# A change to a kernel

A Trainium2 kernel in Tile. Each change is traced through the code before it is run; then its result is given, and at the end why.

## The inputs

From the reference program:

~~~python
D_MODEL = 1024
BATCH = 1
SEQ = 256
DEPTH = 1
N_MEM = 256
EPS = 1e-6
GLA_HEADS = 4
GLA_DK = D_MODEL // 16
GLA_DV = D_MODEL // 8
GLA_RANK = 16
GLA_GATE_NORMALIZER = 16.0
GLA_CHUNK = 64
MOBA_HEADS = 4
MOBA_DH = D_MODEL // 16
MOBA_BLOCK = 256
MOBA_TOPK = 3
MOBA_QBLOCK = 128
MEM_HEADS = 4
MEM_DH = D_MODEL // 16
GLA_QK_W = GLA_HEADS * GLA_DK
GLA_V_W = GLA_HEADS * GLA_DV
MOBA_W = MOBA_HEADS * MOBA_DH
MEM_W = MEM_HEADS * MEM_DH
D_MIX = GLA_V_W + MOBA_W + MEM_W
IN_SPLITS = (GLA_QK_W, GLA_QK_W, GLA_V_W, GLA_V_W, GLA_RANK, MOBA_W, MOBA_W, MOBA_W, MEM_W)
D_IN = sum(IN_SPLITS)
N_GROUPS = 4
EXPERTS_PER_GROUP = 8
N_EXPERTS = N_GROUPS * EXPERTS_PER_GROUP
MOE_TOPK = 2
MOE_FF = D_MODEL // 2
MOE_BLOCK = 128
kernel_name = 'hymba_gla_moba_mem_hmoe_layer'
_drawn_inputs = setup_inputs
def setup_inputs(seed: int = 0) -> dict:
    key = jax.random.key(seed)
    ks = jax.random.split(key, 24)
    L = DEPTH
    def nrm(k, shape, fan_in):
        return jax.random.normal(k, shape, jnp.float32) * fan_in ** -0.5
    def gain(k, shape):
        return 1.0 + 0.02 * jax.random.normal(k, shape, jnp.float32)
    return {
        'x': jax.random.normal(ks[0], (BATCH, SEQ, D_MODEL), jnp.float32),
        'mem': jax.random.normal(ks[1], (BATCH, N_MEM, D_MODEL), jnp.float32),
        'attn_norm_g': gain(ks[2], (L, D_MODEL)),
        'mem_norm_g': gain(ks[3], (L, D_MODEL)),
        'w_in': nrm(ks[4], (L, D_MODEL, D_IN), D_MODEL),
        'w_gla_gk': nrm(ks[5], (L, GLA_RANK, GLA_QK_W), GLA_RANK),
        'b_gla_gk': 0.1 * jax.random.normal(ks[6], (L, GLA_QK_W), jnp.float32),
        'gla_out_norm_g': gain(ks[7], (L, GLA_DV)),
        'moba_q_norm_g': gain(ks[8], (L, MOBA_DH)),
        'moba_k_norm_g': gain(ks[9], (L, MOBA_DH)),
        'w_mem_kv': nrm(ks[10], (L, D_MODEL, 2 * MEM_W), D_MODEL),
        'mem_q_norm_g': gain(ks[11], (L, MEM_DH)),
        'mem_k_norm_g': gain(ks[12], (L, MEM_DH)),
        'w_out': nrm(ks[13], (L, D_MIX, D_MODEL), D_MIX),
        'ffn_norm_g': gain(ks[14], (L, D_MODEL)),
        'w_router_group': nrm(ks[15], (L, D_MODEL, N_GROUPS), D_MODEL),
        'b_router_group': 0.01 * jax.random.normal(ks[16], (L, N_GROUPS), jnp.float32),
        'w_router_expert': nrm(ks[17], (L, N_GROUPS, D_MODEL, EXPERTS_PER_GROUP), D_MODEL),
        'b_router_expert': 0.01 * jax.random.normal(ks[18], (L, N_GROUPS, EXPERTS_PER_GROUP), jnp.float32),
        'w_gate': nrm(ks[19], (L, N_EXPERTS, D_MODEL, MOE_FF), D_MODEL),
        'w_up': nrm(ks[20], (L, N_EXPERTS, D_MODEL, MOE_FF), D_MODEL),
        'w_down': nrm(ks[21], (L, N_EXPERTS, MOE_FF, D_MODEL), MOE_FF),
    }
def setup_inputs(seed=0):
    import zlib
    import numpy as np
    out = dict(_drawn_inputs(seed))
    spreads = {}
    factors = {'mem_norm_g': 8.0,
     'gla_out_norm_g': 25.131,
     'moba_q_norm_g': 29.929,
     'moba_k_norm_g': 29.432,
     'mem_q_norm_g': 8.0,
     'mem_k_norm_g': 8.0,
     'b_router_group': 62.178,
     'b_router_expert': 25.006,
     'b_gla_gk': 2.903,
     'ffn_norm_g': 8.0}
    for name, (base, spread) in spreads.items():
        noise = np.random.default_rng([zlib.crc32(name.encode()), seed]).standard_normal(out[name].shape)
        drawn = base * np.exp(spread * noise) if base else spread * noise
        out[name] = jnp.asarray(drawn.astype(out[name].dtype))
    for name, factor in factors.items():
        out[name] = (out[name] * factor).astype(out[name].dtype)
    return out
~~~

## The kernel

This version passes the check below. Parts that the changes do not touch are left out, as marked.

~~~python
from contextlib import ExitStack
import numpy as np
import concourse.bass as bass
import concourse.tile as tile
from concourse import mybir
from concourse.masks import make_identity
F32 = mybir.dt.float32
F32R = mybir.dt.float32r
BF16 = mybir.dt.bfloat16
I32 = mybir.dt.int32
U32 = mybir.dt.uint32
AF = mybir.ActivationFunctionType
# ... lines 13 to 15 left out
P = 128
T = 256
NT = T // P
D = 1024
KD = D // P
FF = 512
KF = FF // P
NE = 32
EB = 4
C = 32
NB = NE // EB
# ... lines 27 to 32 stand in the diff
SLOPES = [2.0 ** (-8.0 * (h + 1) / H4) for h in range(H4)]
ATTN_CHUNKS = [(name, h) for name in ("mb", "qk", "e", "v", "r", "kv") for h in range(2)] + [("o", h) for h in range(4)]
def moe_chunks():
    out = []
    for b in range(NB):
        out += [((b, kind, c, h), (2, 2, FF)) for c in range(4) for kind in "gu" for h in range(2)]
        if b < NB - 1:
            out += [((b, "d", c, h), (2, D)) for c in range(KF) for h in range(2)]
# ... lines 41 to 44 left out
class InOrder:
    def __init__(self, tc, engine):
        self.tc, self.engine, self.prev = tc, engine, None
    def __getattr__(self, name):
        def call(*args, **kwargs):
            if self.prev is None:
                r = getattr(self.engine, name)(*args, **kwargs)
            else:
                with self.tc.issue_after(self.prev):
                    r = getattr(self.engine, name)(*args, **kwargs)
# ... lines 55 to 64 stand in the diff
        keep = ctx.enter_context(tc.tile_pool(name="keep", bufs=1))
        ring = ctx.enter_context(tc.tile_pool(name="ring", bufs=RING))
        psum = ctx.enter_context(tc.tile_pool(name="psum", bufs=1, space=PSUM))
        fctx = ctx.enter_context(ExitStack())
        work4 = fctx.enter_context(tc.tile_pool(name="work4", bufs=2))
        work = fctx.enter_context(tc.tile_pool(name="work", bufs=3))
        small = fctx.enter_context(tc.tile_pool(name="small", bufs=2))
        fconst = fctx.enter_context(tc.tile_pool(name="fconst", bufs=1))
        stage = fctx.enter_context(tc.tile_pool(name="stage", bufs=3))
        load = nc.sync.dma_start
        pe, dve, act, pool = (InOrder(tc, e) for e in (nc.tensor, nc.vector, nc.scalar, nc.gpsimd))
        def bank(tag, name):
            return psum.tile([P, 512], F32, tag=tag, name=name, bufs=4 if tag == "mm" else 2)
        def bank4(tag, name):
            return bank(tag, name).rearrange("p (a b) -> p a b", a=4)
        def slot(name, dtype=F32):
            return ring.tile([P, 2048], dtype, tag="chunk", name=name)
        def chunk(src, name, shape, v=None):
            v = slot(name) if v is None else v
            load(out=v, in_=src)
            if len(shape) == 2:
                v = v.rearrange("p (a b) -> p a b", a=shape[0])
# ... lines 87 to 168 stand in the diff
        cur = keep.tile([P, 1], F32, name="cur")
        rss = keep.tile([P, NT], F32, name="rss")
        lg = keep.tile([P, NT, 40], F32, name="lg")
        x2_i = x2.rearrange("p t (q i) -> p t i q", i=KD)
        dec = fconst.tile([P, 8], F32, name="dec")
        def rstd_of(ss, n, width, name, r=None):
            ms = small.tile([P, n], F32, name="ms_" + name, tag="ms")
            dve.tensor_scalar(ms, ss, 1.0 / width, EPS, op0=ALU.mult, op1=ALU.add)
            if r is None:
                r = small.tile([P, n], F32, name="rs_" + name, tag="rs", bufs=4)
            pool.tensor_tensor(r, ms, mhalf[:, 0:n], op=ALU.pow)
            return r
        def split(src, hi, lo):
            act.copy(hi, src)
            dve.tensor_tensor(lo, src, hi.bitcast(F32), op=ALU.subtract)
        PASSES = ((0, 0), (1, 0), (0, 1))
        r_x = fconst.tile([P, NT], F32, name="r_x")
        r_mem = fconst.tile([P, NT], F32, name="r_mem")
        def norm(src, r, name):
            junk = work.tile([P, D], BF16, name="junk_" + name, tag="w2")
# ... lines 189 to 199 stand in the diff
            ss = small.tile([P, n], F32, name="ss_" + name, tag="ss")
            dve.tensor_reduce(ss, qn.rearrange("p (a b) -> p a b", b=64), axis=AX.X, op=ALU.add)
            r = rstd_of(ss, n, 64, name)
            yield
            dve.scalar_tensor_tensor(qn.rearrange("p (a b) -> p a b", b=64), ps.rearrange("p (a b) -> p a b", b=64),
                                     rx, r.unsqueeze(2).to_broadcast([P, n, 64]), op0=ALU.mult, op1=ALU.mult)
            yield qn
        def heads_T(qn, t, n, g0, dst, name):
            pt = bank4("tr", f"ptn_{name}{t}")
            for j in range(n // 2):
                pe.transpose(pt[:, j], qn[:, P * j:P * j + P], ident)
            a = n // 4
            dve.tensor_tensor(dst[:, :, P * t:P * t + P].rearrange("p (a b) c -> p a b c", a=a),
                              pt[:, 0:n // 2].rearrange("p (a b) c -> p a b c", a=a),
                              g_qk[:, g0:g0 + a].unsqueeze(2).unsqueeze(3).to_broadcast([P, a, 2, P]), op=ALU.mult)
        def scores(qT, kT, t, n, name):
            ps = [bank("at", f"ps_{name}{par}").rearrange("p (a b) -> p a b", a=2)[:, :, 0:n] for par in range(2)]
# ... lines 217 to 243 left out
        def softmax_T(ex, n, name):
            pT = keep.tile([P, NT, H4, P], F32, name="pT_" + name, tag="xg")
            for jb in range(n // P):
                pt = bank4("tr", f"ptp_{name}{jb}")
# ... lines 248 to 261 left out
        def iota(dst, pattern, base=0, cm=0):
# ... lines 263 to 267 left out
        rel = sh1[:, 2048 - T:2048]
        amask = sh1[:, 1536:1664].bitcast(I32)
        def constants(what):
            if what == "wl":
                pool.memset(wl.bitcast(F32), 0.0)
            elif what == "cmask":
                pool.memset(cmask, 1.0)
                pool.memset(cmask.rearrange("p (a b) -> p a b", b=64)[:, :, 0:1], 0.0)
            elif what == "rel":
                iota(rel, [[-1, T]], base=P, cm=1)
                pool.affine_select(out=rel, in_=rel, pattern=[[-1, T]], base=P, channel_multiplier=1,
                                   compare_op=ALU.is_ge, fill=BIG * 1e3)
            elif what == "amask":
                pool.memset(amask, 1)
                pool.affine_select(out=amask, in_=amask, pattern=[[1, P]], base=0, channel_multiplier=-1,
                                   compare_op=ALU.is_ge, fill=0)
                pool.memset(amask[0:64, 64:128], 0)
        state = {}
        def more_constants():
            state["iota_s"] = iota(const.tile([P, C], F32, name="iota_s"), [[1, C]], base=1)
            state["iota_e"] = iota(const.tile([P, NE], F32, name="iota_e"), [[1, NE]])
            state["iota_g"] = iota(const.tile([P, NE], F32, name="iota_g"), [[1, 4], [0, 8]])
            ltri = state["ltri"] = const.tile([P, P], BF16, name="ltri")
            pool.memset(ltri, 1.0)
            pool.affine_select(out=ltri, in_=ltri, pattern=[[1, P]], base=-1, channel_multiplier=-1,
# ... lines 293 to 300 stand in the diff
        def zero_st(c):
            for par in range(2):
# ... lines 303 to 317 stand in the diff
                passed[name, n] = 0
            passed[name, n] += 1
            return banks[name, n], passed[name, n] == 1, passed[name, n] == KD
        def mm(name, n, t):
            wp = weights[name, n]
            if name == "o":
                src = [mix[n // 4 % 2][:, a, n % 4, P * t:P * t + P] for a in range(2)]
                ps, first, last = sums(f"o{t}", n // 8)
            else:
                src = [(memT if name == "kv" else hT)[a][:, n, P * t:P * t + P] for a in range(2)]
                ps, first, last = sums(name, t)
            if name == "qk":
                for m in range(2):
                    for k, (a, b) in enumerate(PASSES):
                        c = 2 * P * t + P * m
                        pe.matmul(ps[:, T * m:T * m + T], wp[b][:, c:c + P], hT[a][:, n],
                                  start=(first and k == 0 and m == 0), stop=(last and k == 2), skip_group_check=True)
                return
            for k, (a, b) in enumerate(PASSES):
                pe.matmul(ps, src[a], wp[b], start=(first and k == 0), stop=(last and k == 2))
# ... lines 338 to 352 left out
        aT = [sg0[:, 512 * n:512 * n + 512].rearrange("p (a b) -> p a b", a=4) for n in (3, 2)]
        on = [sh1[:, 512 * t:512 * t + 512] for t in range(NT)]
# ... lines 355 to 360 left out
        def mb_norm(t):
            go(f"mbn{t}", head_norm, banks["mb", t], r_x[:, t:t + 1], 8, f"mb{t}")
        def mb_T(t):
            heads_T(state[f"mbn{t}"], t, 8, 0, mbT, "mb")
        def mb_scores(t):
            state[f"mbs{t}"] = scores(mbT[:, 0:2], mbT[:, 2:4], t, P * t + P, f"mb{t}")
        def mb_soft(t):
            n = P * t + P
            go(f"mbe{t}", softmax, state[f"mbs{t}"], n, f"mb{t}", rel[:, T - n:T])
        def mb_softT(t):
            state[f"mbP{t}"] = softmax_T(state[f"mbe{t}"], P * t + P, f"mb{t}")
        def mb_out(t):
# ... lines 373 to 390 stand in the diff
            else:
                pt = bank("at", "pt_rx")[:, 0:T]
                for t in range(NT):
                    pe.matmul(pt[:, P * t:P * t + P], rb[:, t], ident, start=True, stop=True)
                act.copy(rxT, pt)
        def e_out(t):
            if f"mqn{t}" not in running:
                act.activation(vb[:, t], banks["e", t][:, 0:256], AF.Copy, scale=r_x[:, t:t + 1])
            go(f"mqn{t}", head_norm, banks["e", t][:, 256:512], r_x[:, t:t + 1], 4, f"mq{t}")
        def mq_T(t):
            heads_T(state[f"mqn{t}"], t, 4, 2, mqT, "mq")
        def kv_out(t):
            if f"mkn{t}" not in running:
                act.activation(mv[:, t], banks["kv", t][:, 256:512], AF.Copy, scale=r_mem[:, t:t + 1])
            go(f"mkn{t}", head_norm, banks["kv", t][:, 0:256], r_mem[:, t:t + 1], 4, f"mk{t}")
        def mk_T(t):
            heads_T(state[f"mkn{t}"], t, 4, 3, mkT, "mk")
        def mm_scores(t):
            state[f"mms{t}"] = scores(mqT, mkT, t, T, f"mm{t}")
        def mm_soft(t):
            go(f"mme{t}", softmax, state[f"mms{t}"], T, f"mm{t}")
        def mm_softT(t):
            state[f"mmP{t}"] = softmax_T(state[f"mme{t}"], T, f"mm{t}")
# ... lines 414 to 420 stand in the diff
            for i in range(KD):
                for a in range(2):
                    pe.matmul(plr, wl[:, i], hT[a][:, i], start=(i == 0 and a == 0), stop=(i == KD - 1 and a == 1))
            state["lrT"] = work.tile([48, T], F32, name="lrT", tag="w2")
            dve.tensor_tensor(state["lrT"], plr[0:48], rxT[0:48], op=ALU.mult)
        def gate_in():
            pz = bank("at", "pz").rearrange("p (a b) -> p a b", a=2)
            for pr in range(2):
                pe.matmul(pz[:, pr], wgk[:, P * pr:P * pr + P], state["lrT"], start=True, stop=True)
            for pr in range(2):
                act.activation(zabs[:, pr], pz[:, pr], AF.Abs, bias=bgk[:, pr:pr + 1])
            for pr in range(2):
                dve.tensor_scalar(gl[:, pr], pz[:, pr], bgk[:, pr:pr + 1], 0.0, op0=ALU.add, op1=ALU.min)
        def gate_exp():
            act.activation(zabs, zabs, AF.Exp, scale=-1.0)
        def gate_log():
            act.activation(zabs, zabs, AF.Ln, bias=1.0)
            dve.tensor_tensor(gl, gl, zabs, op=ALU.subtract)
# ... lines 439 to 446 left out
        def gate_scale(n):
            e = (e1, e2, e3)[n]
            pool.tensor_tensor(e, e, rxT.unsqueeze(1).to_broadcast([P, 2, T]), op=ALU.mult)
        def chunk_decay():
            dve.tensor_copy(dec, e1.rearrange("p a (c b) -> p (a c) b", b=64)[:, :, 63])
        def decayed():
# ... lines 453 to 456 left out
        def ke_T():
            pt = bank4("tr", "pt_ke")
# ... lines 459 to 462 left out
        def masked():
            for par in range(2):
                dve.copy_predicated(aT[par], amask.unsqueeze(1).to_broadcast([P, 4, P]), state["pa"][par])
        def inside():
# ... lines 467 to 473 left out
        def v_out(t):
            act.activation(vg[:, t], banks["v", t], AF.Copy, scale=r_x[:, t:t + 1])
        def states(part):
# ... lines 477 to 500 left out
        def gla_out(t):
# ... lines 502 to 512 left out
        def gla_norm(t):
# ... lines 514 to 516 left out
            sq = work.tile([P, 512], F32, name=f"sq_g{t}", tag="w2")
# ... lines 518 to 526 left out
        def r_out(t):
            rs = state[f"rs{t}"] = work.tile([P, 512], F32, name=f"rs{t}", tag="w2")
            act.activation(rs, banks["r", t], AF.Silu, scale=r_x[:, t:t + 1])
        def gla_T(t):
            pt = bank4("tr", f"pt_g{t}")
            for h in range(H4):
                pe.transpose(pt[:, h], on[t][:, P * h:P * h + P], ident)
            hi, lo = (mix[0][:, n, :, P * t:P * t + P] for n in range(2))
            act.activation(hi, pt, AF.Copy, scale=gno)
            dve.scalar_tensor_tensor(lo, pt, gno, hi.bitcast(F32), op0=ALU.mult, op1=ALU.subtract)
        def router_weights():
            dve.tensor_tensor(wr, wr, gfn.unsqueeze(1).unsqueeze(3).to_broadcast([P, 5, KD, 8]), op=ALU.mult)
        ssh = small.tile([P, NT, 2], F32, name="ssh", bufs=1)
        xT = {}
        def add(t, half):
            xs = x2[:, t, 512 * half:512 * half + 512]
            dve.tensor_tensor(xs, xs, banks[f"o{t}", half], op=ALU.add)
        def square(t, half):
# ... lines 545 to 551 stand in the diff
            (act.copy, dve.tensor_copy)[v](xT[t, q], pt)
        def rstd(t):
            ss = small.tile([P, 1], F32, name=f"ss2_{t}", tag="ss")
            dve.tensor_tensor(ss, ssh[:, t, 0:1], ssh[:, t, 1:2], op=ALU.add)
            rstd_of(ss, 1, D, f"f{t}", rss[:, t:t + 1])
        pls = []
        def logits(t, q):
            if q == 0:
                pls.append(bank("at", f"pl{t}")[:, 0:40])
            for i in range(4):
# ... lines 562 to 615 stand in the diff
            f(*args)
        iota_s, iota_e, iota_g, ltri, ones = (state[k] for k in ("iota_s", "iota_e", "iota_g", "ltri", "ones"))
        fctx.close()
        route = ctx.enter_context(tc.tile_pool(name="route", bufs=1))
        oh_pool = ctx.enter_context(tc.tile_pool(name="oh", bufs=1))
        ex = ctx.enter_context(tc.tile_pool(name="ex", bufs=2))
        late = ctx.enter_context(tc.tile_pool(name="late", bufs=LATE))
        posm = route.tile([P, NT, NE], F32, name="posm")
        gates = route.tile([P, NT, NE], F32, name="gates")
# ... lines 625 to 628 left out
        tot = route.tile([P, NE], F32, name="tot")
        def sm_tile(shape, name, dtype=F32):
            return route.tile(shape, dtype, name=name)
        gm = sm_tile([P, NT, 8], "gm")
        gi = sm_tile([P, NT, 8], "gi", U32)
        pen = sm_tile([P, NT, NE], "pen")
# ... lines 635 to 671 left out
        def keep_warm(n):
            ps = bank("mm", "warm")[:, 0:256]
# ... lines 674 to 705 left out
        dve.tensor_tensor(gates, exl, den.unsqueeze(2).to_broadcast([P, NT, NE]), op=ALU.mult)
        pt = bank("mm", "ptot")
# ... lines 708 to 735 left out
        def spread(ohg, name):
            ps = bank("tr", "pst_" + name)[:, 0:T]
# ... lines 738 to 743 left out
        def combine(sT, pdn, name, half, first=False, last=False):
# ... lines 745 to 778 left out
        def batch(b, final=False):
            oh = oh0 if b == 0 else batch_onehot(b)
            rows = oh.rearrange("p t a b -> p t (a b)")
# ... lines 782 to 882 left out
        def overflow():
# ... lines 884 to 888 left out
            with tc.If(nblk > 0), tc.For_i(0, nblk, 1):
# ... lines 890 to 913 left out
                for i in range(KD):
                    for w, ps in ((w_gate, pg), (w_up, pu)):
                        wt = ex.tile([P, 1, FF], F32, name="ovw", tag="y", bufs=1)
                        src = w[0, bass.ds(e, 1)].rearrange("e (p i) f -> p e i f", i=KD)
                        nc.gpsimd.dma_start(out=wt, in_=src[:, :, i])
                        nc.tensor.matmul(ps, xg[:, i], wt[:, 0], start=(i == 0), stop=(i == KD - 1))
                hT2 = swiglu_T(pg, pu, "ov")
                pdn = [bank("at", f"pdn_ov{half}") for half in range(2)]
                for i in range(KF):
                    for half in range(2):
                        wt = ex.tile([P, 1, FF], F32, name="ovw", tag="y", bufs=1)
                        src = w_down[0, bass.ds(e, 1)].rearrange("e (i p) n -> p e i n", p=P)
                        nc.gpsimd.dma_start(out=wt, in_=src[:, :, i, 512 * half:512 * half + 512])
                        nc.tensor.matmul(pdn[half], hT2[:, i], wt[:, 0], start=(i == 0), stop=(i == KF - 1))
                for half in range(2):
                    combine(sT, pdn[half], "ov", half)
        for b in range(NB):
            if b == 1:
                overflow_blocks()
            if b == 2:
# ... lines 934 to 944 stand in the diff
               "e": (w_in, 2064), "kv": (w_mem_kv, 0)}
    for n, (name, h) in enumerate(ATTN_CHUNKS):
        src, c = columns[name]
        c += 512 * (h // 2)
        part = src[0].reshape(KD, P, -1)[4 * (h % 2):4 * (h % 2) + 4, :, c:c + 512]
        attn[n] = part.transpose(1, 0, 2).reshape(P, 2048)
    up = {"g": w_gate[0].reshape(NE, P, KD, FF), "u": w_up[0].reshape(NE, P, KD, FF)}
    down = w_down[0].reshape(NE, KF, P, D)
    todo = moe_chunks()
    moe = np.empty((len(todo), P, 2048), f)
    for n, ((b, kind, c, h), shape) in enumerate(todo):
        e = slice(EB * b + 2 * h, EB * b + 2 * h + 2)
        if kind in up:
            part = up[kind][e, :, 2 * c:2 * c + 2].transpose(1, 0, 2, 3)
        elif shape == (2, D):
            part = down[e, c].transpose(1, 0, 2)
        elif shape == (KF, 512):
            part = down[EB * b + h, :, :, 0:512].transpose(1, 0, 2)
# ... lines 963 to 969 stand in the diff
    nc = _bacc.Bacc("TRN2", target_bir_lowering=False, num_devices=1, dynamic_dma_scratch_size=1024)
    arrays, args = {}, []
    for name in _INS:
# ... lines 973 to 980 stand in the diff
    with tile.TileContext(nc) as tc:
        layer(tc, *args)
    r = _run(nc, [arrays], core_ids=[0])
    return r.results[0]["out_0_dram"]
~~~

## The check

Each version is built for the chip and then run in the instruction-level simulator with its race detector on. The run must end, and the outputs must be finite and agree with the reference within bounds. A version can fail by a data race, a semaphore race, a deadlock, NaN or inf, wrong values, a read of memory that it has not written, or a refusal by the build. The simulator fills memory that was never written with NaN and refuses most reads of bytes that still belong to an earlier tile. Tile gives a tile its slot at its first write; tiles of one tag take their slots in the order in which the code first writes them, while other ready work may be reordered; a deadlock over slots is found when the kernel is built.

## Change 1, to the kernel above

~~~diff
--- before.py
+++ after.py
@@ -27,6 +27,7 @@
 NBLK = 16
 EPS = 1e-6
 BIG = 1e30
+HI = 4
 RING = 22
 LATE = 3
 H4 = 4
@@ -55,10 +56,7 @@
             self.prev = r.ins
             return r
         return call
-def layer(tc, x, mem, attn_norm_g, mem_norm_g, w_in, w_gla_gk, b_gla_gk, gla_out_norm_g,
-          moba_q_norm_g, moba_k_norm_g, w_mem_kv, mem_q_norm_g, mem_k_norm_g, w_out,
-          ffn_norm_g, w_router_group, b_router_group, w_router_expert, b_router_expert,
-          w_gate, w_up, w_down, attn_pack, moe_pack, out):
+def layer(tc, x, w_gate, w_up, w_down, attn_pack, moe_pack, t_pack, gain_pack, lr_pack, gk_pack, router_pack, mem, out):
     nc = tc.nc
     with ExitStack() as ctx:
         const = ctx.enter_context(tc.tile_pool(name="const", bufs=1))
@@ -87,82 +85,55 @@
             else:
                 v = v.rearrange("p (a b c) -> p a b c", a=shape[0], b=shape[1])
             return v
+        zeros = work.tile([P, 512], F32, name="zeros", tag="w2").bitcast(BF16)
+        dve.memset(zeros, 0.0)
         ident = const.tile([P, P], F32, name="ident")
         make_identity(nc, ident)
         mhalf = fconst.tile([P, 8], F32, name="mhalf")
         pool.memset(mhalf, -0.5)
-        hT = [slot(f"hT{n}", F32R).rearrange("p (a b) -> p a b", a=KD) for n in range(2)]
-        memT = [slot(f"memT{n}", F32R).rearrange("p (a b) -> p a b", a=KD) for n in range(2)]
-        wl = memT[0].rearrange("p a b -> p (a b)")[:, 0:1024].rearrange("p (a b) -> p a b", a=KD)
-        mix = [m.rearrange("p a b -> p (a b)").rearrange("p (a b c) -> p a b c", a=2, b=4) for m in memT]
+        raw = [slot(f"raw{n}").rearrange("p (a b) -> p a b", a=KD) for n in range(2)]
+        hT, memT = [[slot(f"{name}{a}", F32R) for a in range(2)] for name in ("hT", "memT")]
+        wl = memT[0][:, 0:1024].rearrange("p (a b) -> p a b", a=KD)
+        mix = [m.rearrange("p (a b c) -> p a b c", a=2, b=4) for m in memT]
+        hT, memT = ([m.rearrange("p (a b) -> p a b", a=KD) for m in ms] for ms in (hT, memT))
         sg0, sh0, sh1 = slot("sg0"), slot("sh0"), slot("sh1")
-        for s in (sg0, sh0, sh1):
+        for s in (sg0, sh0, sh1, *[m.bitcast(F32).rearrange("p a b -> p (a b)") for m in hT + memT]):
             pool.memset(s[:, 0:1], 0.0)
-        for s in [m[:, 0, 0:2] for m in hT + memT]:
-            pool.memset(s.bitcast(F32), 0.0)
-        win = w_in[0].rearrange("(i p) e -> p i e", p=P)
-        def load_mem(t):
-            r = mem_slot[0][:, D * t:D * t + D]
-            load(out=r, in_=mem[0, P * t:P * t + P])
-            return r
-        gain_rows = [sg0[0:8, 1024:1152], sg0[32:47, 1024:1152]]
-        gain_cols = fconst.tile([P, 24], F32, name="gain_cols")
-        gfn = fconst.tile([P, KD], F32, name="gfn")
-        g_attn, g_mem = (gain_cols[:, 8 * n:8 * n + 8] for n in range(2))
-        g_qk, gno, bgk = gain_cols[:, 16:20], gain_cols[:, 20:21], gain_cols[:, 21:23]
-        chunks = {}
-        def load_chunk(name, h):
-            chunks[name, h] = chunk(attn_pack[ATTN_CHUNKS.index((name, h))], f"w_{name}{h}", (4, 512))
+        gains = const.tile([P, 40], F32, name="gains")
+        g_attn, g_mem, g_ffn, gfn = (gains[:, n:n + 8] for n in (0, 8, 24, 32))
+        g_qk, gno, bgk = gains[:, 16:20], gains[:, 20:21], gains[:, 21:23]
         x2 = keep.tile([P, NT, D], F32, name="x2")
-        g_ffn = const.tile([P, KD], F32, name="g_ffn")
-        wr = fconst.tile([P, 5, KD, 8], F32, name="wr")
-        br = fconst.tile([P, 40], F32, name="br")
+        wrb = fconst.tile([P, 360], F32, name="wrb")
+        wr = wrb[:, 0:320].rearrange("p (g i e) -> p g i e", g=5, i=KD)
+        br = wrb[:, 320:360]
         wlr = sh1[:, 0:128].rearrange("p (a b) -> p a b", a=KD)
         wgk = sg0[0:48, 512:768]
-        pool.memset(wgk, 0.0)
-        mems, mem_slot = {}, []
+        chunks, mems = {}, {}
+        def load_chunk(name, h, part=None):
+            src = attn_pack[ATTN_CHUNKS.index((name, h))]
+            if part is None:
+                chunks[name, h] = chunk(src, f"w_{name}{h}", (4, 512))
+                return
+            if part == 0:
+                chunks[name, h] = slot(f"w_{name}{h}").rearrange("p (a b) -> p a b", a=4)
+            load(out=chunks[name, h][:, 2 * part:2 * part + 2],
+                 in_=src.rearrange("p (a b) -> p a b", a=4)[:, 2 * part:2 * part + 2])
+        def load_T(n, q):
+            load(out=raw[n][:, 4 * q:4 * q + 4], in_=t_pack[n, q].rearrange("p (a b) -> p a b", a=4))
         def load_x(t):
             load(out=x2[:, t], in_=x[0, P * t:P * t + P])
-        def load_small(what):
-            rows = gain_rows[1]
-            if what == "attn":
-                load(out=gain_rows[0], in_=attn_norm_g[0].rearrange("(i p) -> i p", p=P))
-            elif what == "mem":
-                mem_slot.append(slot("mem"))
-                mems.update((t, load_mem(t)) for t in range(NT))
-            elif what == "mem gain":
-                load(out=rows[0:8], in_=mem_norm_g[0].rearrange("(i p) -> i p", p=P))
-            elif what == "ffn":
-                load(out=g_ffn, in_=ffn_norm_g[0].rearrange("(p i) -> p i", i=KD))
-                load(out=gfn.rearrange("p (q j) -> p q j", q=2), in_=ffn_norm_g[0].rearrange("(q p j) -> p q j", q=2, j=4))
-            elif what == "qk gains":
-                for n, g in enumerate((moba_q_norm_g, moba_k_norm_g, mem_q_norm_g, mem_k_norm_g)):
-                    for half in range(2):
-                        load(out=rows[8 + n:9 + n, 64 * half:64 * half + 64], in_=g[0:1])
-            elif what == "gla":
-                load(out=rows[12:13], in_=gla_out_norm_g[0:1])
-                load(out=rows[13:15], in_=b_gla_gk[0].rearrange("(n p) -> n p", p=P))
-            elif what == "lr":
-                load(out=wlr, in_=win[:, :, 1536:1552])
-            elif what == "gk":
-                for p0 in (0, 32):
-                    load(out=wgk[p0:p0 + 16], in_=w_gla_gk[0])
-            elif what == "router":
-                for q in range(2):
-                    load(out=wr[:, 0, 4 * q:4 * q + 4, 0:4],
-                         in_=w_router_group[0].rearrange("(q p j) g -> q p j g", q=2, j=4)[q])
-                    load(out=wr[:, 1:5, 4 * q:4 * q + 4].rearrange("p g j e -> p g (j e)"),
-                         in_=w_router_expert[0].rearrange("g (q p j) e -> q p g (j e)", q=2, j=4)[q])
-                load(out=br[:, 0:4], in_=b_router_group[0:1, :].broadcast_to([P, 4]))
-                load(out=br[:, 8:40], in_=b_router_expert.rearrange("l g e -> l (g e)").broadcast_to([P, 32]))
+        def load_mem():
+            m = slot("mem").rearrange("p (a b) -> p a b", a=NT)
+            for t in range(NT):
+                mems[t] = m[:, t]
+                load(out=mems[t], in_=mem[0, P * t:P * t + P])
         loads = [
-            (load_x, 0), (load_x, 1), (load_small, "attn"), (load_chunk, "mb", 0), (load_small, "mem gain"),
-            (load_small, "lr"), (load_chunk, "mb", 1), (load_chunk, "qk", 0), (load_small, "qk gains"),
-            (load_small, "mem"), (load_small, "gk"), (load_chunk, "e", 0), (load_small, "gla"), (load_chunk, "qk", 1),
-            (load_chunk, "o", 0), (load_chunk, "e", 1), (load_chunk, "v", 0), (load_chunk, "kv", 1),
-            (load_chunk, "r", 0), (load_chunk, "kv", 0), (load_chunk, "v", 1), (load_chunk, "r", 1),
-            (load_small, "ffn"), (load_chunk, "o", 2), (load_chunk, "o", 3), (load_chunk, "o", 1),
-            (load_small, "router"),
+            (load, gains, gain_pack), (load_T, 0, 0), (load_chunk, "mb", 0, 0), (load_chunk, "mb", 0, 1), (load_T, 0, 1),
+            (load_chunk, "mb", 1), (load, sh1[:, 0:128], lr_pack), (load_chunk, "qk", 0), (load_x, 0), (load_x, 1),
+            (load_chunk, "qk", 1), (load, wgk, gk_pack), (load_chunk, "e", 0), (load_chunk, "e", 1), (load_T, 1, 0),
+            (load_T, 1, 1), (load_mem,), (load_chunk, "kv", 0), (load_chunk, "kv", 1), (load_chunk, "v", 0),
+            (load_chunk, "v", 1), (load_chunk, "r", 0), (load_chunk, "r", 1), (load_chunk, "o", 1), (load_chunk, "o", 3),
+            (load, wrb, router_pack), (load_chunk, "o", 0), (load_chunk, "o", 2),
         ]
         for f, *args in loads:
             f(*args)
@@ -189,11 +160,10 @@
             ss = small.tile([P, 1], F32, name="ss_" + name, tag="ss")
             act.activation(junk, src, AF.Square, accum_out=ss)
             rstd_of(ss, 1, D, name, r)
-        def norm_T(xh, t, q, dst, name):
-            pt = bank4("tr", f"pt_{name}{q}")
-            for j in range(4):
-                pe.transpose(pt[:, j], xh[:, 512 * q + P * j:512 * q + P * j + P], ident)
-            split(pt, *(d[:, 4 * q:4 * q + 4, P * t:P * t + P] for d in dst))
+        def T_split(n, k):
+            src, (hi, lo), gain = raw[n][:, k], ((hT, memT)[n][a][:, k] for a in range(2)), (g_attn, g_mem)[n][:, k:k + 1]
+            act.activation(hi, src, AF.Copy, scale=gain)
+            dve.scalar_tensor_tensor(lo, src, gain, hi.bitcast(F32), op0=ALU.mult, op1=ALU.subtract)
         def head_norm(ps, rx, n, name):
             qn = work.tile([P, 512], F32, name="qn_" + name, tag="w2")[:, 0:64 * n]
             act.activation(qn, ps, AF.Square, scale=rx)
@@ -293,8 +263,6 @@
                                compare_op=ALU.is_ge, fill=0.0)
             state["ones"] = const.tile([P, P], BF16, name="ones")
             pool.memset(state["ones"], 1.0)
-            pool.memset(wr[:, 0, :, 4:8], 0.0)
-            pool.memset(br[:, 4:8], -BIG)
             pool.memset(cur, 0.0)
         def zero_aT(n):
             pool.memset(aT[n], 0.0)
@@ -303,15 +271,14 @@
                 pool.memset(st[c][64 * par:64 * par + 64, :, P - P * par:2 * P - P * par], 0.0)
         weights, banks, passed = {}, {}, {}
         def w(name, n):
-            src = chunks[name, n // 4][:, n % 4]
-            hi, lo = weights[name, n] = [stage.tile([P, 512], F32R, name=f"{name}{n}_{part}", tag=part, bufs=bufs)
-                                         for part, bufs in (("hi", 3), ("lo", 2))]
-            if name == "o":
-                split(src, hi, lo)
-            else:
-                gain = (g_mem if name == "kv" else g_attn)[:, n:n + 1]
-                act.activation(hi, src, AF.Copy, scale=gain)
-                dve.scalar_tensor_tensor(lo, src, gain, hi.bitcast(F32), op0=ALU.mult, op1=ALU.subtract)
+            hi, lo = (stage.tile([P, 512], F32R, name=f"{name}{n}_{v}", tag=v, bufs=HI) for v in ("hi", "lo"))
+            split(chunks[name, n // 4][:, n % 4], hi, lo)
+            weights[name, n] = hi, lo
+        def w4(name, n):
+            parts = [slot(f"{name}{n}_{v}", F32R).rearrange("p (a b) -> p a b", a=4) for v in ("hi", "lo")]
+            for m in range(4):
+                split(chunks[name, n // 4][:, m], *(v[:, m] for v in parts))
+                weights[name, n + m] = [v[:, m] for v in parts]
         def sums(name, n):
             if (name, n) not in banks:
                 banks[name, n] = bank("mm", f"p_{name}{n}")
@@ -373,18 +340,12 @@
             pv(vb, state[f"mbP{t}"], t, P * t + P, 0, f"mb{t}")
         def x_norm(t):
             norm(x2[:, t], r_x[:, t:t + 1], f"x{t}")
-        def x_T(t, q):
-            norm_T(x2[:, t], t, q, hT, f"x{t}")
+        def x_split(k):
+            T_split(0, k)
         def mem_norm(t):
             norm(mems[t], r_mem[:, t:t + 1], f"m{t}")
-        def mem_T(t, q):
-            norm_T(mems[t], t, q, memT, f"m{t}")
-        def gains_T(n):
-            rows = gain_rows[n]
-            p0, k = 32 * n, rows.shape[0]
-            pt = bank("tr", f"pt_gain{n}")[:, 0:k]
-            pe.transpose(pt, rows, ident[p0:p0 + k, p0:p0 + k])
-            act.copy(gain_cols[:, 8 * n:8 * n + k], pt)
+        def mem_split(k):
+            T_split(1, k)
         def rx_T(part):
             if part == 0:
                 dve.tensor_copy(rb, r_x.unsqueeze(2).to_broadcast([P, NT, P]))
@@ -414,7 +375,6 @@
         def mm_out(t):
             pv(mv, state[f"mmP{t}"], t, T, 2, f"mm{t}")
         def lr_split():
-            dve.tensor_tensor(wlr, wlr, g_attn.unsqueeze(2).to_broadcast([P, KD, 16]), op=ALU.mult)
             split(wlr, *(wl[:, :, 32 * n:32 * n + 16] for n in range(2)))
         def lr_proj():
             plr = bank("at", "plr")[:, 0:T]
@@ -545,7 +505,7 @@
             junk = work.tile([P, 512], F32, name=f"junk2_{t}{half}", tag="w2")
             act.activation(junk, x2[:, t, 512 * half:512 * half + 512], AF.Square, accum_out=ssh[:, t, half:half + 1])
         def row_T(t, q, v):
-            xT[t, q] = stage.tile([P, 4, P], F32, name=f"xT{t}{q}", tag=("hi", "lo")[q], bufs=3 - q)
+            xT[t, q] = work4.tile([P, 4, P], F32, name=f"xT{t}{q}", tag="w4")
             pt = bank4("tr", f"pt_f{t}{q}")
             for j in range(4):
                 pe.transpose(pt[:, j], x2[:, t, 512 * q + j:512 * q + 512:4], ident)
@@ -562,54 +522,59 @@
                 pe.matmul(pls[t], xT[t, q][:, i], wr[:, :, 4 * q + i], start=(q == 0 and i == 0), stop=(q == 1 and i == 3))
         def bias(t):
             dve.scalar_tensor_tensor(lg[:, t], pls[t], rss[:, t:t + 1], br, op0=ALU.mult, op1=ALU.add)
+        def warm_up(n):
+            ps = bank("tr", "warm_up")
+            for _ in range(n):
+                pe.matmul(ps, zeros[:, 0:P], zeros[:, 0:512], start=True, stop=True)
         order = [
-            (constants, "amask"), (x_T, 0, 1), (gains_T, 0), (x_norm, 1), (x_T, 1, 0), (w, "mb", 0), (w, "mb", 1),
-            (x_T, 0, 0), (x_T, 1, 1), (w, "mb", 3), (x_norm, 0), (mm, "mb", 0, 1), (w, "mb", 4), (constants, "rel"),
-            (mm, "mb", 1, 1), (mm, "mb", 0, 0), (mm, "mb", 1, 0), (rx_T, 0), (constants, "wl"), (w, "mb", 2),
-            (w, "mb", 6), (mm, "mb", 3, 0), (w, "mb", 5), (w, "mb", 7), (mm, "mb", 3, 1), (lr_split,),
-            (mm, "mb", 4, 0), (mm, "mb", 4, 1), (w, "qk", 2), (mm, "mb", 2, 0), (mm, "mb", 2, 1), (mm, "mb", 6, 0),
-            (mm, "mb", 6, 1), (mm, "mb", 5, 1), (mem_T, 0, 1), (w, "qk", 1), (mm, "mb", 5, 0), (mm, "mb", 7, 1),
-            (mm, "mb", 7, 0), (mm, "qk", 2, 0), (mb_norm, 1), (w, "qk", 0), (mm, "qk", 2, 1), (mm, "qk", 1, 0),
-            (w, "qk", 3), (mb_norm, 0), (mem_norm, 1), (mm, "qk", 1, 1), (mm, "qk", 0, 1), (mm, "qk", 0, 0),
-            (zero_aT, 0), (w, "qk", 4), (w, "qk", 5), (mb_norm, 0), (mm, "qk", 3, 0), (mem_norm, 0), (mm, "qk", 3, 1),
-            (gains_T, 1), (rx_T, 1), (lr_proj,), (mem_T, 0, 0), (mb_norm, 1), (mm, "qk", 5, 0), (w, "qk", 6),
-            (gate_in,), (w, "e", 1), (mm, "qk", 4, 0), (mm, "qk", 4, 1), (mm, "qk", 5, 1), (mb_T, 0), (w, "qk", 7),
-            (mm, "qk", 6, 0), (mm, "qk", 6, 1), (gate_exp,), (mm, "e", 1, 0), (gate_log,), (w, "e", 0),
+            (constants, "amask"), (warm_up, 10), (x_split, 0), (w, "mb", 0), (x_split, 1), (w, "mb", 1),
+            (mm, "mb", 0, 0), (mm, "mb", 0, 1), (x_split, 2), (w, "mb", 2), (mm, "mb", 1, 0), (mm, "mb", 1, 1),
+            (x_split, 3), (w, "mb", 3), (mm, "mb", 2, 0), (mm, "mb", 2, 1), (x_split, 4), (w, "mb", 4),
+            (mm, "mb", 3, 0), (mm, "mb", 3, 1), (x_split, 5), (w, "mb", 5), (mm, "mb", 4, 0), (mm, "mb", 4, 1),
+            (x_split, 6), (w, "mb", 6), (mm, "mb", 5, 0), (mm, "mb", 5, 1), (x_split, 7), (w, "mb", 7),
+            (mm, "mb", 6, 0), (mm, "mb", 6, 1), (mm, "mb", 7, 0), (mm, "mb", 7, 1), (x_norm, 1), (x_norm, 0),
+            (constants, "rel"), (rx_T, 0), (constants, "wl"), (lr_split,), (w, "qk", 2), (mem_split, 4),
+            (mem_split, 5), (w, "qk", 1), (mm, "qk", 2, 0), (mb_norm, 1), (w, "qk", 0), (mm, "qk", 2, 1),
+            (mm, "qk", 1, 0), (w, "qk", 3), (mb_norm, 0), (mem_norm, 1), (mm, "qk", 1, 1), (mm, "qk", 0, 1),
+            (mm, "qk", 0, 0), (zero_aT, 0), (w, "qk", 4), (w, "qk", 5), (mb_norm, 0), (mm, "qk", 3, 0), (mem_norm, 0),
+            (mm, "qk", 3, 1), (rx_T, 1), (lr_proj,), (mem_split, 6), (mem_split, 7), (mb_norm, 1), (mm, "qk", 5, 0),
+            (w, "qk", 6), (gate_in,), (w, "e", 1), (mm, "qk", 4, 0), (mm, "qk", 4, 1), (mm, "qk", 5, 1), (mb_T, 0),
+            (w, "qk", 7), (mm, "qk", 6, 0), (mm, "qk", 6, 1), (gate_exp,), (mm, "e", 1, 0), (gate_log,), (w, "e", 0),
             (mm, "e", 1, 1), (w, "e", 2), (mm, "qk", 7, 0), (mm, "qk", 7, 1), (mm, "e", 0, 1), (w, "e", 5),
             (constants, "cmask"), (gate_cum,), (w, "e", 3), (gate_exps,), (mm, "e", 0, 0), (mm, "e", 2, 1), (mb_T, 1),
-            (w, "e", 7), (mm, "e", 2, 0), (mm, "e", 5, 0), (mem_T, 1, 0), (gate_scale, 1), (w, "e", 4),
-            (gate_scale, 2), (mm, "e", 3, 1), (mm, "e", 3, 0), (mm, "e", 5, 1), (mb_scores, 0), (mm, "e", 7, 0),
-            (chunk_decay,), (decayed,), (mm, "e", 7, 1), (w, "e", 6), (mm, "e", 4, 0), (mm, "e", 4, 1), (w, "kv", 0),
-            (ke_T,), (mb_soft, 0), (mm, "e", 6, 1), (w, "kv", 1), (mm, "e", 6, 0), (w, "kv", 4), (mm, "kv", 0, 0),
-            (mm, "kv", 0, 1), (gate_scale, 0), (e_out, 0), (mem_T, 1, 1), (mb_scores, 1), (e_out, 0), (mm, "kv", 1, 0),
-            (mm, "kv", 1, 1), (w, "kv", 2), (mm, "kv", 4, 1), (mm, "kv", 4, 0), (e_out, 1), (mm, "kv", 2, 1),
-            (w, "kv", 3), (mm, "kv", 2, 0), (e_out, 1), (mm, "kv", 3, 1), (mm, "kv", 3, 0), (w, "kv", 6),
-            (mm, "kv", 6, 1), (mb_soft, 0), (w, "kv", 5), (mm, "kv", 6, 0), (mb_soft, 1), (mm, "kv", 5, 0),
-            (w, "v", 0), (mm, "kv", 5, 1), (zero_st, 2), (mq_T, 1), (inside,), (mb_soft, 0), (zero_aT, 1),
-            (mm, "v", 0, 0), (w, "kv", 7), (masked,), (w, "v", 2), (w, "v", 1), (mm, "v", 0, 1), (mb_softT, 0),
-            (mm, "kv", 7, 1), (mm, "kv", 7, 0), (mb_out, 0), (mm, "v", 2, 0), (w, "v", 3), (mm, "v", 2, 1),
-            (kv_out, 1), (mm, "v", 1, 1), (kv_out, 0), (mm, "v", 1, 0), (w, "v", 6), (w, "v", 5), (kv_out, 1),
-            (mm, "v", 3, 1), (mm, "v", 3, 0), (mq_T, 0), (mm, "v", 6, 0), (w, "v", 4), (mm, "v", 5, 1), (zero_st, 1),
-            (mm, "v", 6, 1), (kv_out, 0), (mk_T, 1), (w, "r", 0), (mb_soft, 1), (mm, "v", 5, 0), (mm, "v", 4, 1),
-            (mm, "v", 4, 0), (mk_T, 0), (mm, "r", 0, 0), (mm, "r", 0, 1), (w, "r", 1), (w, "r", 2), (mm_scores, 0),
-            (mb_soft, 1), (mm, "r", 1, 0), (w, "v", 7), (mb_softT, 1), (mm, "r", 1, 1), (mm, "r", 2, 1), (mm_soft, 0),
-            (w, "r", 5), (more_constants,), (mb_out, 1), (mm, "r", 2, 0), (mm, "v", 7, 0), (mm_soft, 0), (w, "r", 4),
-            (v_out, 0), (mm, "v", 7, 1), (w, "r", 3), (mm, "r", 5, 0), (mm_scores, 1), (mm, "r", 5, 1), (v_out, 1),
-            (mm, "r", 4, 1), (w, "r", 6), (mm, "r", 4, 0), (mm, "r", 3, 0), (zero_st, 3), (w, "r", 7), (mm, "r", 3, 1),
-            (mm, "r", 6, 1), (mm, "r", 6, 0), (mm_soft, 0), (router_weights,), (w, "o", 5), (mm_soft, 1),
-            (mm, "r", 7, 0), (mm, "r", 7, 1), (w, "o", 4), (states, 0), (states, 1), (mm, "o", 4, 1), (r_out, 0),
-            (r_out, 1), (mm_soft, 1), (mm, "o", 4, 0), (mm, "o", 5, 0), (gla_out, 0), (gla_norm, 0), (mm_softT, 0),
-            (mm_soft, 1), (gla_out, 1), (w, "o", 12), (mm_out, 0), (gla_norm, 0), (gla_norm, 1), (mm, "o", 12, 1),
-            (mm_softT, 1), (mm, "o", 12, 0), (mm, "o", 5, 1), (w, "o", 6), (w, "o", 13), (gla_norm, 1), (mm_out, 1),
-            (w, "o", 14), (gla_T, 0), (mm, "o", 13, 0), (w, "o", 7), (mm, "o", 13, 1), (mm, "o", 6, 0),
-            (mm, "o", 6, 1), (gla_T, 1), (w, "o", 15), (mm, "o", 14, 1), (mm, "o", 14, 0), (mm, "o", 7, 1),
-            (mm, "o", 7, 0), (w, "o", 0), (w, "o", 1), (mm, "o", 15, 0), (w, "o", 2), (w, "o", 3), (mm, "o", 15, 1),
-            (mm, "o", 0, 1), (mm, "o", 0, 0), (mm, "o", 1, 1), (mm, "o", 1, 0), (mm, "o", 2, 1), (mm, "o", 2, 0),
-            (mm, "o", 3, 1), (mm, "o", 3, 0), (w, "o", 9), (add, 0, 0), (add, 1, 0), (mm, "o", 9, 0), (mm, "o", 9, 1),
-            (w, "o", 8), (row_T, 0, 0, 0), (mm, "o", 8, 1), (mm, "o", 8, 0), (w, "o", 11), (w, "o", 10),
-            (row_T, 1, 0, 0), (mm, "o", 11, 0), (mm, "o", 10, 0), (mm, "o", 10, 1), (mm, "o", 11, 1), (square, 0, 0),
-            (logits, 0, 0), (add, 0, 1), (square, 1, 0), (add, 1, 1), (row_T, 0, 1, 0), (row_T, 1, 1, 1),
-            (logits, 1, 0), (logits, 0, 1), (square, 0, 1), (rstd, 0), (square, 1, 1), (rstd, 1), (bias, 0),
+            (w, "e", 7), (mm, "e", 2, 0), (mm, "e", 5, 0), (mem_split, 0), (mem_split, 1), (gate_scale, 1),
+            (w, "e", 4), (gate_scale, 2), (mm, "e", 3, 1), (mm, "e", 3, 0), (mm, "e", 5, 1), (mb_scores, 0),
+            (mm, "e", 7, 0), (chunk_decay,), (decayed,), (mm, "e", 7, 1), (w, "e", 6), (mm, "e", 4, 0),
+            (mm, "e", 4, 1), (w, "kv", 0), (ke_T,), (mb_soft, 0), (mm, "e", 6, 1), (w, "kv", 1), (mm, "e", 6, 0),
+            (w, "kv", 4), (mm, "kv", 0, 0), (mm, "kv", 0, 1), (gate_scale, 0), (e_out, 0), (mem_split, 2),
+            (mem_split, 3), (mb_scores, 1), (e_out, 0), (mm, "kv", 1, 0), (mm, "kv", 1, 1), (w, "kv", 2),
+            (mm, "kv", 4, 1), (mm, "kv", 4, 0), (e_out, 1), (mm, "kv", 2, 1), (w, "kv", 3), (mm, "kv", 2, 0),
+            (e_out, 1), (mm, "kv", 3, 1), (mm, "kv", 3, 0), (w, "kv", 6), (mm, "kv", 6, 1), (mb_soft, 0),
+            (w, "kv", 5), (mm, "kv", 6, 0), (mb_soft, 1), (mm, "kv", 5, 0), (w, "v", 0), (mm, "kv", 5, 1),
+            (zero_st, 2), (mq_T, 1), (inside,), (mb_soft, 0), (zero_aT, 1), (mm, "v", 0, 0), (w, "kv", 7), (masked,),
+            (w, "v", 2), (w, "v", 1), (mm, "v", 0, 1), (mb_softT, 0), (mm, "kv", 7, 1), (mm, "kv", 7, 0), (mb_out, 0),
+            (mm, "v", 2, 0), (w, "v", 3), (mm, "v", 2, 1), (kv_out, 1), (mm, "v", 1, 1), (kv_out, 0), (mm, "v", 1, 0),
+            (w, "v", 6), (w, "v", 5), (kv_out, 1), (mm, "v", 3, 1), (mm, "v", 3, 0), (mq_T, 0), (mm, "v", 6, 0),
+            (w, "v", 4), (mm, "v", 5, 1), (zero_st, 1), (mm, "v", 6, 1), (kv_out, 0), (mk_T, 1), (w, "r", 0),
+            (mb_soft, 1), (mm, "v", 5, 0), (mm, "v", 4, 1), (mm, "v", 4, 0), (mk_T, 0), (mm, "r", 0, 0),
+            (mm, "r", 0, 1), (w, "r", 1), (w, "r", 2), (mm_scores, 0), (mb_soft, 1), (mm, "r", 1, 0), (w, "v", 7),
+            (mb_softT, 1), (mm, "r", 1, 1), (mm, "r", 2, 1), (mm_soft, 0), (w, "r", 5), (more_constants,),
+            (mb_out, 1), (mm, "r", 2, 0), (mm, "v", 7, 0), (mm_soft, 0), (w, "r", 4), (v_out, 0), (mm, "v", 7, 1),
+            (w, "r", 3), (mm, "r", 5, 0), (mm_scores, 1), (mm, "r", 5, 1), (v_out, 1), (mm, "r", 4, 1), (w, "r", 6),
+            (mm, "r", 4, 0), (mm, "r", 3, 0), (zero_st, 3), (w, "r", 7), (mm, "r", 3, 1), (mm, "r", 6, 1),
+            (mm, "r", 6, 0), (mm_soft, 0), (router_weights,), (w, "o", 5), (mm_soft, 1), (mm, "r", 7, 0),
+            (mm, "r", 7, 1), (w, "o", 4), (states, 0), (states, 1), (mm, "o", 4, 1), (r_out, 0), (r_out, 1),
+            (mm_soft, 1), (mm, "o", 4, 0), (mm, "o", 5, 0), (gla_out, 0), (gla_norm, 0), (mm_softT, 0), (mm_soft, 1),
+            (gla_out, 1), (w, "o", 12), (mm_out, 0), (gla_norm, 0), (gla_norm, 1), (mm, "o", 12, 1), (mm_softT, 1),
+            (mm, "o", 12, 0), (mm, "o", 5, 1), (w, "o", 6), (w, "o", 13), (gla_norm, 1), (mm_out, 1), (w, "o", 14),
+            (gla_T, 0), (mm, "o", 13, 0), (w, "o", 7), (mm, "o", 13, 1), (mm, "o", 6, 0), (mm, "o", 6, 1), (gla_T, 1),
+            (w, "o", 15), (mm, "o", 14, 1), (mm, "o", 14, 0), (mm, "o", 7, 1), (mm, "o", 7, 0), (mm, "o", 15, 0),
+            (mm, "o", 15, 1), (w4, "o", 0), (w4, "o", 8), (mm, "o", 0, 0), (mm, "o", 1, 0), (mm, "o", 2, 0),
+            (mm, "o", 3, 0), (add, 0, 0), (mm, "o", 8, 0), (row_T, 0, 0, 0), (mm, "o", 9, 0), (square, 0, 0),
+            (mm, "o", 10, 0), (mm, "o", 11, 0), (logits, 0, 0), (add, 0, 1), (mm, "o", 0, 1), (row_T, 0, 1, 0),
+            (square, 0, 1), (mm, "o", 1, 1), (mm, "o", 2, 1), (logits, 0, 1), (rstd, 0), (mm, "o", 3, 1), (bias, 0),
+            (add, 1, 0), (mm, "o", 8, 1), (row_T, 1, 0, 0), (square, 1, 0), (mm, "o", 9, 1), (mm, "o", 10, 1),
+            (logits, 1, 0), (mm, "o", 11, 1), (add, 1, 1), (row_T, 1, 1, 0), (square, 1, 1), (rstd, 1),
             (logits, 1, 1),
         ]
         for f, *args in order:
@@ -934,11 +899,10 @@
                 prefetch(RING - 1)
                 overflow()
             batch(b, final=(b == NB - 1))
-_INS = ['x', 'mem', 'attn_norm_g', 'mem_norm_g', 'w_in', 'w_gla_gk', 'b_gla_gk', 'gla_out_norm_g',
-        'moba_q_norm_g', 'moba_k_norm_g', 'w_mem_kv', 'mem_q_norm_g', 'mem_k_norm_g', 'w_out',
-        'ffn_norm_g', 'w_router_group', 'b_router_group', 'w_router_expert', 'b_router_expert',
-        'w_gate', 'w_up', 'w_down']
-def packed(w_in, w_mem_kv, w_out, w_gate, w_up, w_down):
+_INS = ['x', 'w_gate', 'w_up', 'w_down']
+def packed(x, mem, w_in, w_mem_kv, w_out, w_gate, w_up, w_down, attn_norm_g, mem_norm_g, moba_q_norm_g, moba_k_norm_g,
+           mem_q_norm_g, mem_k_norm_g, gla_out_norm_g, b_gla_gk, w_gla_gk, ffn_norm_g, w_router_group, b_router_group,
+           w_router_expert, b_router_expert):
     f = np.float32
     attn = np.empty((len(ATTN_CHUNKS), P, 2048), f)
     columns = {"o": (w_out, 0), "qk": (w_in, 0), "v": (w_in, 512), "r": (w_in, 1024), "mb": (w_in, 1552),
@@ -963,7 +927,27 @@
         else:
             part = down[e, :, :, 256 * (c + 1):256 * (c + 2)].transpose(2, 0, 1, 3)
         moe[n] = part.reshape(P, 2048)
-    return attn, moe
+    ts = np.stack([a[0].T.reshape(2, 4, P, T).transpose(0, 2, 1, 3).reshape(2, P, 4 * T) for a in (x, mem)])
+    gains = np.zeros((P, 40), f)
+    for n, g in enumerate((attn_norm_g, mem_norm_g)):
+        gains[:, 8 * n:8 * n + 8] = g[0].reshape(KD, P).T
+    for n, g in enumerate((moba_q_norm_g, moba_k_norm_g, mem_q_norm_g, mem_k_norm_g)):
+        gains[:, 16 + n] = np.concatenate([g[0], g[0]])
+    gains[:, 20] = gla_out_norm_g[0]
+    gains[:, 21:23] = b_gla_gk[0].reshape(2, P).T
+    gains[:, 24:32] = ffn_norm_g[0].reshape(P, KD)
+    gains[:, 32:40] = ffn_norm_g[0].reshape(2, P, 4).transpose(1, 0, 2).reshape(P, KD)
+    lr = w_in[0].reshape(KD, P, -1)[:, :, 1536:1552].transpose(1, 0, 2).reshape(P, KD * 16)
+    gk = np.zeros((48, 256), f)
+    gk[0:16] = gk[32:48] = w_gla_gk[0]
+    wr = np.zeros((P, 5, 2, 4, 8), f)
+    wr[:, 0, :, :, 0:4] = w_router_group[0].reshape(2, P, 4, 4).transpose(1, 0, 2, 3)
+    wr[:, 1:5] = w_router_expert[0].reshape(4, 2, P, 4, 8).transpose(2, 0, 1, 3, 4)
+    br = np.full((P, 40), -BIG, f)
+    br[:, 0:4] = b_router_group[0]
+    br[:, 8:40] = b_router_expert[0].reshape(NE)
+    router = np.concatenate([wr.reshape(P, 320), br], 1)
+    return [np.ascontiguousarray(a, f) for a in (attn, moe, ts, gains, lr, gk, router, mem)]
 def kernel(**inputs):
     import concourse.bacc as _bacc
     from concourse.bass_utils import run_bass_kernel_spmd as _run
@@ -973,8 +957,8 @@
         a = np.ascontiguousarray(inputs[name])
         arrays[f"in_{name}_dram"] = a
         args.append(nc.dram_tensor(f"in_{name}_dram", a.shape, mybir.dt.from_np(a.dtype), kind="ExternalInput").ap())
-    packs = packed(*(np.asarray(inputs[name]) for name in ("w_in", "w_mem_kv", "w_out", "w_gate", "w_up", "w_down")))
-    for name, a in zip(("attn_pack", "moe_pack"), packs):
+    packs = packed(**{name: np.asarray(a) for name, a in inputs.items()})
+    for name, a in zip(("attn_pack", "moe_pack", "t_pack", "gain_pack", "lr_pack", "gk_pack", "router_pack", "mem"), packs):
         arrays[f"in_{name}_dram"] = a
         args.append(nc.dram_tensor(f"in_{name}_dram", a.shape, F32, kind="ExternalInput").ap())
     args.append(nc.dram_tensor("out_0_dram", (1, T, D), F32, kind="ExternalOutput").ap())
~~~

### Trace

1. Hunks in order.
 - `HI = 4`.
 - `layer` takes packed inputs.
 - `zeros` (tag "w2") and its memset; `raw` slots; `hT`/`memT` rearranged; the `gains` tile replaces `gain_cols`, `gfn` and `g_ffn`; `wrb` holds `wr` and `br`; new load list.
 - `norm_T` becomes `T_split`.
 - The memsets of `wr` and `br` go.
 - `w` is a plain split with "hi"/"lo" at 4 bufs each; `w4` takes two ring slots.
 - `gains_T` goes; `lr_split` loses its gain multiply.
 - `row_T` moves to tag "w4"; `warm_up` is added; `order` is new.
 - Host: `packed` builds eight arrays.

2. Host against kernel arguments. `packed` returns attn, moe, ts, gains, lr, gk, router, mem; the zip names follow that order, and `layer` takes x, w_gate, w_up, w_down, then those eight, then out. `packed(**...)` names 22 parameters, the 22 inputs of the reference. This matches.

3. Is `raw` laid out like the weights? `a[0].T` is [1024, 256]; reshape (2,4,128,256) and transpose give [q, p, 4·256]. `load_T(n, q)` puts block j of q at k = 4q+j, so partition p holds feature 128k+p. The attention pack uses `reshape(KD, P, -1)`, the same feature. For k=0, 5 and 7 the features start at 0, 640 and 896. Gains `g[0].reshape(KD, P).T` give column k, feature 128k+p. Equal.

4. Is the gain applied exactly once? `T_split` scales `hT` by `g_attn` and `memT` by `g_mem`; `w` no longer scales; `lr_split` no longer scales, and `lr_proj` reads `hT`. "o" reads `mix`, which never had that gain. The row factor r_x is still applied at the evacuations (`scale=rx`, `rxT`). Once on every path.

5. The other packs. Columns 16 to 19, 20 and 21:23 are the old `gain_cols` positions (8+8, 8+12, 8+13). `wr` as (P,5,2,4,8) flattens to g, i=4q+j, e, and `row_T` takes column 512q+j+4p, which is feature (q,p,j). Padding columns 4:8 are 0 in `wr` and -BIG in `br`, replacing the removed memsets. `gk` is zero in rows 16:32, replacing `pool.memset(wgk, 0.0)`. Every byte of `wgk`, `wrb` and `gains[:, 0:40]` comes from a DMA, so none is unwritten.

6. Does `wl` collide with the new split order? `wl` is memT[0] columns 0:1024, that is k 0 to 3. Between `constants "wl"` and `lr_proj` only `mem_split` 4 and 5 run, on columns 1024:1536. `mem_split` 6 and 7 come after, and 0 to 3 later still, so the overwrite of `wl` follows its reader `lr_proj` in code and Tile orders it. `kv` 0 and 1 follow splits 0 and 1; `kv` 4 follows split 4; `kv` 2 and 3 follow splits 2 and 3. Each operand is written first.

7. Ring slots, 22. First writes: sg0, sh0, sh1, hT 2, memT 2 (7), raw0 8, mb0 9, mb1 10, qk0 11, qk1 12, e0 13, e1 14, raw1 15, mem 16, kv0 and kv1 18, v 20, r 22, then o1, o3, o0, o2 (23 to 26), then four `w4` tiles (27 to 30). The 23rd needs one release: raw0 is last read by `x_split 7`, mb0 by `w mb 3`, mb1 by `w mb 7`, qk0 by `w qk 3`. None of these depends on an "o" load. For 27 to 30, qk1, e0, e1, raw1, mem, kv, v and r chunks are all last read earlier in `order`. With a free pool of slots, no cycle. A strict rotation would hand tile 28 the slot of memT[0], alive as `mix[0]`; but allocation is from free slots, so that suspicion fails.

8. Stage slots: four each. ACT gets past the fifth `w` only when the matmuls of one of the four before it are done. The mb stretch keeps at most two alive. In the o stretch the writes are 5, 4, 12, 6, 13, 14, 7, 15: number 13 stands behind both matmuls of 5 (`mm o 5 1` stands before `w o 6`), 14 behind those of 4, 7 behind those of 12, and 15 behind those of 6. No wait points forward.

9. Accumulation in o. Bank (o0,0) takes 4,5,6,7 then 0,1,2,3: eight, and `stop` falls at 3, before `add 0 0`. Bank (o0,1) takes 12 to 15 then 8 to 11 before `add 0 1`. Banks (o1,0) and (o1,1) likewise end at `mm o 3 1` and `mm o 11 1`, before their adds. Four "mm" banks serve four sums, with r0 and r1 evacuated by `r_out` before the last two open. `w4` fills weights 0 to 3 and 8 to 11 from chunks o0 and o2, the right n // 4.

10. The tail. Each of `row_T` 0,0 / 0,1 / 1,0 / 1,1 has its `logits` after it, so "w4" with two buffers rotates; the 1,1 pair ends the list. `pls` is appended at `logits 0 0` and `logits 1 0`, index equal to t. `rstd 0` follows both squares of t=0, `bias 0` follows `rstd 0` and `logits 0 1`. `bias 1` is absent from both old and new lists; its call lies in unprinted lines.

11. `warm_up`: `zeros` is 512 fp32 seen as 1024 bf16, fully memset on DVE; PE reads [128,128] and [128,512] bf16 and writes one 2 KiB "tr" bank with start=True. The Trainium skill allows 512 fp32 outputs in one bank. Nobody reads it; a later "tr" tile on its bank waits for the bank's release.

12. The mb norms. `x_norm` 1 and 0 stand before `rx_T 0` and `mb_norm`, so r_x is written before its reads. `mems` is filled in the load list ahead of `mem_norm`. `T_split` is an activation and a `scalar_tensor_tensor` with SBUF inputs from partition 0, legal by the Trainium skill's quadrant rule (VectorE: DVE Perf Modes).

13. Space. Stage grows from 5 to 8 buffers of 2 KiB, 6 KiB per partition; gains and wrb replace equal bytes. The ring alone is 176 KiB, so the front phase is tight, but several tiles are in unprinted lines and the total cannot be formed. This is the remaining doubt.

14. Weighing. No printed line gives a race, cycle, unwritten read or wrong layout. The riskiest new access is `mem_split` beside `wl` in memT[0], closed by splits 0 to 3 standing after `lr_proj`. A build refusal for space stays possible; a pass is the forecast.

Verdict before the run: it passes the check (chance of passing: 80 in 100).

### Result

The version passed the check.

## Why change 1 passed

A near version produced NaN or inf:

~~~text
NonfiniteError: dt.float32@sh0_98_set+1024:[[2048, 128], [1, 512]]_acted has 50426 nonfinite elements, 76.9439697265625%
~~~

From that version to this one:

~~~diff
--- before.py
+++ after.py
@@ -534,19 +534,19 @@
             (x_split, 6), (w, "mb", 6), (mm, "mb", 5, 0), (mm, "mb", 5, 1), (x_split, 7), (w, "mb", 7),
             (mm, "mb", 6, 0), (mm, "mb", 6, 1), (mm, "mb", 7, 0), (mm, "mb", 7, 1), (x_norm, 1), (x_norm, 0),
-            (constants, "rel"), (rx_T, 0), (constants, "wl"), (lr_split,), (w, "qk", 2), (mem_split, 0),
-            (mem_split, 1), (w, "qk", 1), (mm, "qk", 2, 0), (mb_norm, 1), (w, "qk", 0), (mm, "qk", 2, 1),
+            (constants, "rel"), (rx_T, 0), (constants, "wl"), (lr_split,), (w, "qk", 2), (mem_split, 4),
+            (mem_split, 5), (w, "qk", 1), (mm, "qk", 2, 0), (mb_norm, 1), (w, "qk", 0), (mm, "qk", 2, 1),
             (mm, "qk", 1, 0), (w, "qk", 3), (mb_norm, 0), (mem_norm, 1), (mm, "qk", 1, 1), (mm, "qk", 0, 1),
             (mm, "qk", 0, 0), (zero_aT, 0), (w, "qk", 4), (w, "qk", 5), (mb_norm, 0), (mm, "qk", 3, 0), (mem_norm, 0),
-            (mm, "qk", 3, 1), (rx_T, 1), (lr_proj,), (mem_split, 2), (mem_split, 3), (mb_norm, 1), (mm, "qk", 5, 0),
+            (mm, "qk", 3, 1), (rx_T, 1), (lr_proj,), (mem_split, 6), (mem_split, 7), (mb_norm, 1), (mm, "qk", 5, 0),
             (w, "qk", 6), (gate_in,), (w, "e", 1), (mm, "qk", 4, 0), (mm, "qk", 4, 1), (mm, "qk", 5, 1), (mb_T, 0),
             (w, "qk", 7), (mm, "qk", 6, 0), (mm, "qk", 6, 1), (gate_exp,), (mm, "e", 1, 0), (gate_log,), (w, "e", 0),
             (mm, "e", 1, 1), (w, "e", 2), (mm, "qk", 7, 0), (mm, "qk", 7, 1), (mm, "e", 0, 1), (w, "e", 5),
             (constants, "cmask"), (gate_cum,), (w, "e", 3), (gate_exps,), (mm, "e", 0, 0), (mm, "e", 2, 1), (mb_T, 1),
-            (w, "e", 7), (mm, "e", 2, 0), (mm, "e", 5, 0), (mem_split, 4), (mem_split, 5), (gate_scale, 1),
+            (w, "e", 7), (mm, "e", 2, 0), (mm, "e", 5, 0), (mem_split, 0), (mem_split, 1), (gate_scale, 1),
             (w, "e", 4), (gate_scale, 2), (mm, "e", 3, 1), (mm, "e", 3, 0), (mm, "e", 5, 1), (mb_scores, 0),
             (mm, "e", 7, 0), (chunk_decay,), (decayed,), (mm, "e", 7, 1), (w, "e", 6), (mm, "e", 4, 0),
             (mm, "e", 4, 1), (w, "kv", 0), (ke_T,), (mb_soft, 0), (mm, "e", 6, 1), (w, "kv", 1), (mm, "e", 6, 0),
-            (w, "kv", 4), (mm, "kv", 0, 0), (mm, "kv", 0, 1), (gate_scale, 0), (e_out, 0), (mem_split, 6),
-            (mem_split, 7), (mb_scores, 1), (e_out, 0), (mm, "kv", 1, 0), (mm, "kv", 1, 1), (w, "kv", 2),
+            (w, "kv", 4), (mm, "kv", 0, 0), (mm, "kv", 0, 1), (gate_scale, 0), (e_out, 0), (mem_split, 2),
+            (mem_split, 3), (mb_scores, 1), (e_out, 0), (mm, "kv", 1, 0), (mm, "kv", 1, 1), (w, "kv", 2),
             (mm, "kv", 4, 1), (mm, "kv", 4, 0), (e_out, 1), (mm, "kv", 2, 1), (w, "kv", 3), (mm, "kv", 2, 0),
             (e_out, 1), (mm, "kv", 3, 1), (mm, "kv", 3, 0), (w, "kv", 6), (mm, "kv", 6, 1), (mb_soft, 0),
~~~

`wl` is a view of memT[0], columns 0:1024, which are feature blocks k 0 to 3. `constants("wl")` and `lr_split` fill it, and `lr_proj` reads it through `pe.matmul(plr, wl[:, i], hT[a][:, i], ...)`. `mem_split(k)` writes block k of both memT tiles. In the passing order only `(mem_split, 4), (mem_split, 5)` stand between `(lr_split,)` and `(lr_proj,)`; they touch columns 1024:1536. Blocks 0 to 3 are written after `lr_proj`, and Tile then keeps those writes behind its reads.

The near version has `(mem_split, 0), (mem_split, 1)` in that place. They overwrite columns 0:512, so `wl[:, 0]` to `wl[:, 3]` hold `mem` times a gain near 8 instead of low-rank gate weights of about 1/32. Tile orders the accesses as the code writes them, so there is no race, only the wrong operand. The gate pre-activations grow, and an exponential of the cumulated gate likely overflows. The message names an activation on sh0, columns 1024:1536, whose result has 50426 nonfinite elements. The lines of that activation are left out, so that last link is likely, not shown.

The deciding rule comes from the code: an alias must not be rewritten before its last reader in code order.

The trace in hindsight. Step 6 decided it: it placed `wl` on blocks 0 to 3 and found only splits 4 and 5 ahead of `lr_proj`, exactly the lines where the near version differs. Step 8 sampled the mb and o stretches only; a recount of qk and e also finds each fifth `w` behind its fourth predecessor's matmuls. Not traced: `mix` reuses memT as well, where `(mm, "kv", 7, 0)` precedes `(mb_out, 0)`. Step 7 guessed at allocation from free slots and did not see the prefetch lines; step 10 left `bias 1` to unprinted lines. Step 13 left space open. The result settles the slot and space doubts for the build, and the values within the check's bounds; a run on the chip is not run.

To carry over. When writes into a tile are reordered by block and another name views part of that tile, map the view to block indices and check that no block under it is rewritten between the view's fill and its last read.
